# A change to a kernel

A Trainium2 kernel in raw Bass. Each change is traced through the code before it is run; then its result is given, and at the end why.

## The inputs

From the reference program:

~~~python
D_MODEL = 1024
BATCH = 1
SEQ = 256
DEPTH = 1
CHUNK = 64
PLE_DIM = 256
BRANCH_WIDTH = D_MODEL // 2
N_BRANCH = 4
SG_BLOCK = 128
SG_GROUPS = 4
SG_WIDTH = BRANCH_WIDTH
GLA_HEADS = 4
GLA_DK = 64
GLA_DV = BRANCH_WIDTH // GLA_HEADS
GLA_RANK = 16
GLA_TAU = 16.0
ATT_HEADS = 8
ATT_HD = BRANCH_WIDTH // ATT_HEADS
ATT_BAND = 9
MAX_REL = 256
REL_TABLE = CHUNK + MAX_REL
CONV_WIDTH = BRANCH_WIDTH
CONV_K = 31
D_FF = 4 * D_MODEL
EPS = 1e-6
NEG_INF = -1e30
IN_SPLITS = (SG_WIDTH, SG_WIDTH,
             GLA_HEADS * GLA_DK, GLA_HEADS * GLA_DK, GLA_HEADS * GLA_DV, GLA_HEADS * GLA_DV, GLA_RANK,
             ATT_HEADS * ATT_HD, ATT_HEADS * ATT_HD, ATT_HEADS * ATT_HD,
             CONV_WIDTH, CONV_WIDTH)
IN_COLS = 2 * SG_WIDTH + 2 * GLA_HEADS * GLA_DK + 2 * GLA_HEADS * GLA_DV + GLA_RANK + 3 * ATT_HEADS * ATT_HD + 2 * CONV_WIDTH
M_HEADS = 4
M_HEAD_DIM = 128
M_WIDTH = M_HEADS * M_HEAD_DIM
M_CONV = 4
M_CHUNK = 64
A_HEADS = 8
A_HEAD_DIM = 64
N_MOD = 6
def setup_inputs(seed=0):
    out = dict(first_inputs(seed))
    for name, value in second_inputs(seed + 1).items():
        if name != "x":
            out[name + "_2"] = value
    return out
def setup_inputs(seed=0):
    import zlib
    import numpy as np
    out = dict(_drawn_inputs(seed))
    spreads = {}
    factors = {'sg_ln_g': 4.262,
     'sg_ln_b': 8.0,
     'gla_b_a': 4.42,
     'gla_norm_g': 3.788,
     'conv_dw_b': 4.11,
     'conv_ln_g': 3.356,
     'conv_ln_b': 8.0,
     'b_gate': 8.0,
     'norm3_g': 8.0,
     'b_ple_gate': 8.0,
     'ada_b_2': 2.75,
     'norm1_g_2': 8.0,
     'norm2_g_2': 8.0,
     'normf_g_2': 26.611,
     'conv_b_2': 175.21,
     'm_norm_g_2': 31.552}
    for name, (base, spread) in spreads.items():
        noise = np.random.default_rng([zlib.crc32(name.encode()), seed]).standard_normal(out[name].shape)
        drawn = base * np.exp(spread * noise) if base else spread * noise
        out[name] = jnp.asarray(drawn.astype(out[name].dtype))
    for name, factor in factors.items():
        out[name] = (out[name] * factor).astype(out[name].dtype)
    return out
~~~

## The kernel

This version passes the check below. Parts that the changes do not touch are left out, as marked.

~~~python
from contextlib import ExitStack
import numpy as np
import concourse.bass as bass
from concourse import mybir
F32 = mybir.dt.float32
F32R = mybir.dt.float32r
I32 = mybir.dt.int32
ALU = mybir.AluOpType
ACT = mybir.ActivationFunctionType
AXX = mybir.AxisListType.X
D = 1024
T = 256
# ... lines 13 to 95 left out
    off, at = {}, 0
# ... lines 97 to 144 left out
LATE = 214
BETWEEN = {40: 3, 68: 7, 183: 5}
STEPS = {
    "r1": ([3], [4], [3, 5]),
    "xa": ([], [5, 6, 7, 9, 10], [5, 6, 7, 9]),
    "ga": ([12], [13], []),
# ... lines 151 to 159 stand in the diff
    "ada": ([], ADA, [58]),
    "sums": ([SUMS], [SUMS + 1, SUMS + 2], []),
    "r2": ([98], [96, 100, 101], [98]),
    "xb": ([], [173, 174, 175, 176, 177, 177], [174, 175, 176, 177]),
    "emb": ([], [165, 167, 169], [165, 167, 169]),
    "aw": ([173], [], []),
# ... lines 166 to 177 left out
    "mconv": ([], [*range(179, 188), 188, 188, 189], [182, 185, 188, 190]),
    "r4": ([232.5, 235], [], []),
    "x4": ([], [233, 234, 234, 234, 234, 234], [233, 234, 234, 235]),
    "zfin": ([], [235, 236, 237, 238], [236, 237]),
    "between": (list(BETWEEN), [], []),
}
# ... lines 184 to 190 stand in the diff
    def up(self, *name, by=1):
        self.n += by
        for each in (name if isinstance(name[0], tuple) else (name,)):
            self.value[each] = self.n
        return self.h, by
    def at(self, *name):
        return self.h, self.value[name] if self.fixed else 0
# ... lines 198 to 202 left out
    def wait_ge(self, h, value):
        if self.seen.get(h.name, 0) < value:
            self.seen[h.name] = value
            self.engine.wait_ge(h, value)
# ... lines 207 to 211 left out
def build(nc, A, out):
# ... lines 213 to 218 left out
    for name, after in STEPS.items():
# ... lines 220 to 228 left out
    with ctx:
# ... lines 230 to 253 left out
        nrm = sb("nrm", [128, 5 * T])
        acc, aw, std = nrm[:, 0:T], nrm[:, T:2 * T], nrm[:, 2 * T:3 * T]
        rbc, rbc2 = nrm[:, 3 * T:4 * T], nrm[:, 4 * T:5 * T]
        hv = [t512[i][:, j * T:(j + 1) * T] for i in range(2) for j in range(2)]
        banks = [ctx.enter_context(nc.psum_tensor(f"bank{i}", [128, 512], F32)) for i in range(8)]
        p1 = ExitStack()
        s1 = lambda name, shape, dt=F32: sb(name, shape, dt, p1)
# ... lines 261 to 263 left out
        TB = s1("TB", [128, 8, 384])
        bc1 = s1("bc1", [128, 1792])
        sgw = s1("sgw", [128, 4, 128])
        wa2 = s1("wa2", [16, 256])
# ... lines 268 to 270 left out
        gates = s1("gates", [128, 8, T])
        merged = s1("merged", [128, 8, T])
        u_t = merged[:, 0:4, :]
        vt = merged[:, 4:8, :].rearrange("p (a b) t -> p a (b t)", a=2)
        Yhi = [s1(f"Yhi{i}", [128, 4, T], F32R) for i in range(3)]
        Ylo = [s1(f"Ylo{i}", [128, 4, T], F32R) for i in range(3)]
        St = s1("St", [128, 4, 2, 128])
        Zhi, Zlo = (Yhi[1], Yhi[2]), (Ylo[1], Ylo[2])
        gk = s1("gk", [128, 2, 256])
        gv = s1("gv", [128, 2, 512])
        gq = s1("gq", [128, 2, T])
        gr = s1("gr", [128, 4, T])
        aT = nrm[:, 0:T]
        la = s1("la", [128, 2, 256])
        lb = s1("lb", [128, 2, 256])
        aq = s1("aq", [128, 4, T])
        ak = s1("ak", [128, 4, T])
        av = s1("av", [128, 2, 512])
        ypad = s1("ypad", [128, 4, 30 + T])
        cv = s1("cv", [128, 4, T])
        cg = s1("cg", [128, 4, T])
        dec = s1("dec", [128, 2, 4])
# ... lines 293 to 299 stand in the diff
        s2 = lambda name, shape, dt=F32: sb(name, shape, dt, p2)
        Fhi = s2("Fhi", [128, 32, T], F32R)
        Flo = s2("Flo", [128, 32, T], F32R)
        Bhi = s2("Bhi", [128, 2, T], F32R)
        arows = s2("arows", [128, 4, 768])
        s2("gap8", [128, 16])
# ... lines 306 to 316 left out
        aw2 = nrm[:, 0:2 * T]
# ... lines 318 to 373 left out
        def col(name, i=0, p=slice(0, 128)):
            return cols[p, COFF[name] + i:COFF[name] + i + 1]
        def mat(name, n=128):
            return mats[:, MATS[name]:MATS[name] + n]
        ident = mat("I")
        pairv = lambda b: b[:, :].rearrange("p (j t) -> p j t", j=2)
# ... lines 380 to 386 stand in the diff
        ar_in = signals("ar0 ar1 ar2 ar3")
        g1_in, cols_in, mats_in, bc1_in, sgw_in, wa2_in, tb_in, c_in, pos_in, pT_in, bc2_in, bg_in, stored = signals(
            "g1 cols_l mats_l bc1_l sgw_l wa2_l tb_l c_l pos_l pT_l bc2_l bg_l stored")
        hi, lo_v, mm, drained_s, drained_v = signals("hi lo_v mm drained_s drained_v")
        sq, added, summed, root, rstd = signals("sq added summed root rstd")
# ... lines 392 to 401 left out
        sg_v, sg_s, sg_pe = signals("sg_v sg_s sg_pe")
        gla_v, gla_s, gla_pe = signals("gla_v gla_s gla_pe")
        att_v, att_s, att_pe = signals("att_v att_s att_pe")
# ... lines 405 to 431 left out
        def drained(name, p):
            return (drained_s if drained_s.has(name, p) else drained_v).at(name, p)
        def sync_program(sp):
            w = Waiting(sp)
            def load_slab(s):
                if s >= NRAW:
                    w.wait_ge(*hi.at(s - NRAW))
                    w.wait_ge(*low(s - NRAW))
                sp.dma_start(raw[:, s % NRAW, :], A["stream"][s]).then_inc(*raw_in[s % NRAW].up(s, by=16))
            def fetch(n):
                if n < NADA:
                    if n >= 4:
                        w.wait_ge(*ada_v.at(n - 4))
                    else:
                        w.wait_ge(*gla_s.at("hi", 3))
                        w.wait_ge(*gla_v.at("lo", 3))
# ... lines 448 to 458 left out
            def rope():
                for n, p in enumerate(ROPE):
                    w.wait_ge(*drained("aqk", p))
# ... lines 462 to 469 left out
            for q, c in enumerate(XTILES):
                sp.dma_start(H[:, c, :], A["xT"][:, c, :]).then_inc(*x_in[q].up("in", by=16))
                load_slab(q)
            load_slab(3)
            sp.dma_start(cols[:, 8:NCOL], A["cols"][:, 8:NCOL]).then_inc(*cols_in.up("in", by=16))
            load_slab(4)
            load_slab(5)
            sp.dma_start(mats[:, :], A["mats"]).then_inc(*mats_in.up("in", by=16))
            load_slab(6)
            for name in NAMES:
                if name == "gt1":
                    w.wait_ge(*gla_pe.at("o", 1))
                    w.wait_ge(*gla_v.at("lo", 3))
# ... lines 483 to 487 left out
                if name == "gq":
                    sp.dma_start(TB[:, :, :], A["TB"]).then_inc(*tb_in.up("in", by=16))
                if name == "ff1":
                    w.wait_ge(*mm.at("wo", 3))
                    sp.dma_start(posi, A["pos"]).then_inc(*pos_in.up("in", by=16))
                    sp.dma_start(pT, A["pT"]).then_inc(*pT_in.up("in", by=16))
                if name == "mq0":
# ... lines 495 to 497 left out
                    sp.dma_start(bgates[:, :], A["cols"][0:8, at:at + 1].rearrange("c o -> o c").broadcast_to([128, 8]),
                                 allow_slow_non_contiguous=True
                                 ).then_inc(*bg_in.up("in", by=16))
                    sp.dma_start(bc2[:, :], A["bc2"]).then_inc(*bc2_in.up("in", by=16))
                for what, n in EVENTS[name]:
# ... lines 503 to 510 left out
                    if n == 7:
                        sp.dma_start(bc1[:, :], A["bc1"]).then_inc(*bc1_in.up("in", by=16))
                        sp.dma_start(sgw[:, :, :], A["sgw"]).then_inc(*sgw_in.up("in", by=16))
                        sp.dma_start(wa2[:, :], A["wa2"]).then_inc(*wa2_in.up("in", by=16))
            for h in range(2):
                for q in range(2):
                    at = slice(4 * q, 4 * q + 4)
                    w.wait_ge(*out_v.at(h, q))
                    sp.dma_start(out[:, at, TOK[h]], H[:, at, TOK[h]]).then_inc(*stored.up(h, q, by=16))
            w.wait_ge(*stored.at(1, 1))
        def tensor_program(pe):
# ... lines 522 to 532 left out
            def r1():
                w.wait_ge(*ones_v.at("set"))
                w.wait_ge(*added.at("r1", 4))
                for tt in range(2):
                    i = pe.matmul(banks[5][:, tt:tt + 1], t512[0][:, tt * 128:tt * 128 + 128], ones[:, 0:1],
                                  start=True, stop=True)
                i.then_inc(*summed.up("r1c"))
                pe.matmul(banks[3][:, 0:T], ones[:, :], t512[0][:, 0:T], start=True, stop=True
# ... lines 541 to 547 stand in the diff
                              ).then_inc(*conv_pe.up(tag))
                    yield
            def ga():
                w.wait_ge(*mats_in.at("in"))
                for tt in range(2):
                    w.wait_ge(*ga_s.at("rows", tt))
                    i = pe.transpose(banks[6][0:16, tt * 128:tt * 128 + 128], gat[:, tt, :], ident)
                i.then_inc(*gla_pe.up("ga"))
                yield
            def sg():
                for gp in range(2):
                    b = banks[(4, 7)[gp]]
                    w.wait_ge(*sgm_g.at("set"))
                    w.wait_ge(*sg_v.at("done", 1))
                    w.wait_ge(*drained("gv", 1))
# ... lines 563 to 569 left out
            def gla():
# ... lines 571 to 578 left out
                w.wait_ge(*gla_v.at("la"))
# ... lines 580 to 588 left out
                w.wait_ge(*drained("gv", 1))
                w.wait_ge(*gla_v.at("kd"))
                w.wait_ge(*gla_s.at("dec"))
                for c in range(4):
                    tt, ps = c // 2, slice(64 * (c % 2), 64 * (c % 2) + 64)
                    b = banks[(5, 6, 7, 4)[c]]
                    if c == 2:
                        w.wait_ge(*sg_v.at("add", 1, 1))
# ... lines 597 to 601 left out
                w.wait_ge(*drained("gq", 0))
                w.wait_ge(*gla_v.at("state", 3))
                for pr in range(2):
                    for c in range(4):
                        at = slice(pr * 256 + c * 64, pr * 256 + c * 64 + 64)
                        for hf in range(2):
                            hs = slice(64 * hf, 64 * hf + 64)
                            i = pe.matmul(banks[(6, 5)[hf]][:, at], St[hs, c, pr, :],
                                          gq[hs, pr, c * 64:(c + 1) * 64], start=True, stop=True)
                            if (pr, c) == (1, 3):
                                i.then_inc(*gla_pe.up("o", hf))
                yield
                for hf in range(2):
                    if hf:
                        w.wait_ge(*gla_s.at("root", 0))
                    w.wait_ge(*gla_s.at("sq", hf))
                    pe.matmul(banks[7][:, :], ones[:, :], scr[:, 0:512], start=True, stop=True
# ... lines 619 to 659 stand in the diff
                w.wait_ge(*ada_v.at(NADA - 1))
                w.wait_ge(*att_s.at("p", 3, 1))
                for j in range(6):
                    i = pe.transpose(banks[6 + j // 4][:, j % 4 * 128:j % 4 * 128 + 128],
                                     aacc[:, j * 128:j * 128 + 128], ident)
                i.then_inc(*ada_pe.up("turned"))
# ... lines 666 to 673 left out
            def normed():
                w.wait_ge(*added.at("A", 4))
                w.wait_ge(*drained("mq1", 1))
# ... lines 677 to 679 left out
            def ifg_task():
                w.wait_ge(*drained("mq1", 0))
# ... lines 682 to 688 left out
                for tt in range(2):
                    i = pe.transpose(b[:, 128 + tt * 128:256 + tt * 128], rc2[:, tt, :], ident)
                i.then_inc(*ifg_pe.up("rows"))
                yield
            def mlstm():
                for hp in range(2):
                    for i in range(2):
                        b = banks[3 + i]
                        w.wait_ge(*drained("mva", 1))
                        w.wait_ge(*drained("mvb", 1))
# ... lines 699 to 720 left out
                    for i in range(2):
# ... lines 722 to 724 left out
                        pe.matmul(b[:, 0:256], mv[:, 0, vs], Wt[:, i, 0:256], start=True, stop=False,
                                  skip_group_check=True)
                        pe.matmul(b[:, 128:256], mv[:, 1, vs], Wt[:, i, 256:384], start=False, stop=True,
                                  skip_group_check=True).then_inc(*ml_pe.up("h", hp, i))
# ... lines 729 to 736 left out
            def att2():
                for hp in range(4):
                    w.wait_ge(*rope_v.at("done", hp // 2))
                    w.wait_ge(*rope_v.at("done", 2 + hp // 2))
                    for hf in range(2):
                        hs = slice(64 * hf, 64 * hf + 64)
# ... lines 743 to 745 left out
                        pe.matmul(b[:, 0:128], a8[hs, hp, 0:128], a8[hs, 4 + hp, 0:128], start=True, stop=True)
                        pe.matmul(b[:, 128:384], a8[hs, hp, 128:256], a8[hs, 4 + hp, 0:256], start=True, stop=True
                                  ).then_inc(*att2_pe.up("s", hp, hf))
                    yield
                    for hf in range(2):
                        b, sp = banks[5 + hf], pbuf2[hf][0]
                        w.wait_ge(*att2_v.at("w", hp, hf))
                        for j in range(3):
                            i = pe.transpose(b[:, j * 128:(j + 1) * 128], sp[:, j * 128:(j + 1) * 128], ident)
                        i.then_inc(*att2_pe.up("t", hp, hf))
                    yield
                    w.wait_ge(*drained("av2", 1))
# ... lines 758 to 761 left out
                    for hf in range(2):
                        h, pt = 2 * hp + hf, pbuf2[hf][1]
                        o = banks[7][64 * hf:64 * hf + 64, 0:T]
                        w.wait_ge(*att2_s.at("p", hp, hf))
                        pe.matmul(o, av2[:, 0, h * 64:(h + 1) * 64], pt[:, 0:256], start=True, stop=False,
                                  skip_group_check=True)
                        pe.matmul(o[:, 128:256], av2[:, 1, h * 64:(h + 1) * 64], pt[:, 256:384], start=False,
                                  stop=True, skip_group_check=True).then_inc(*att2_pe.up("o", hp, hf))
# ... lines 770 to 777 left out
            tasks = {"between": between(), "ga": ga(), "r1": r1(), "r4": r4(), "conv": conv(), "sg": sg(), "gla": gla(), "att": att(), "sums": sums(), "r2": r2(),
                     "A": normed(), "aw": weighted(), "ifg": ifg_task(), "mlstm": mlstm(), "att2": att2()}
            def ready(name, k):
                if name in UNNORMED:
                    w.wait_ge(*xh_s.at(k))
                    w.wait_ge(*xh_v.at(k))
                    return Yhi[1 + k // 4][:, k % 4, :], Ylo[1 + k // 4][:, k % 4, :]
                if name == "br0":
                    w.wait_ge(*sg_s.at("hi", k // 2))
                    w.wait_ge(*sg_v.at("lo", k // 2))
                    return Yhi[0][:, k, :], Ylo[0][:, k, :]
                if name == "br1":
                    w.wait_ge(*gla_s.at("hi", k))
                    w.wait_ge(*gla_v.at("lo", k))
                    return Yhi[2][:, k, :], Ylo[2][:, k, :]
                if name == "br3":
                    w.wait_ge(*conv_s.at("hi", k))
# ... lines 795 to 802 stand in the diff
                    w.wait_ge(*merge_s.at(*of))
                    w.wait_ge(*merge_v.at("lo", *of))
                    return Zhi[k // 4][:, k % 4, :], Zlo[k // 4][:, k % 4, :]
                if name in ("ff1", "pg"):
                    of = {"ff1": "wo", "pg": "ff2"}[name]
                    w.wait_ge(*ga_s.at(of, k))
# ... lines 809 to 814 left out
                if name == "ple":
                    w.wait_ge(*emb_s.at("hi"))
                    w.wait_ge(*emb_v.at("lo"))
# ... lines 818 to 824 left out
                if name == "pa":
                    w.wait_ge(*att2_s.at("hi", k))
                    w.wait_ge(*att2_v.at("lo", k))
                    return Yahi[:, k, :], Yalo[:, k, :]
                if name == "pm":
                    w.wait_ge(*ml_s.at("hi", k))
                    w.wait_ge(*ml_v.at("lo", k))
                    return Ymhi[:, k, :], Ymlo[:, k, :]
                if name == "wo2":
                    w.wait_ge(*merge2_s.at(k // 2))
                    w.wait_ge(*merge2_v.at("lo", k // 2))
# ... lines 836 to 857 left out
            def bank(name, p):
                if (name, p) in ASIDE:
                    return banks[ASIDE[name, p]]
                if len(held) >= 3:
                    w.wait_ge(*drained(*held[-3]))
                held.append((name, p))
                return banks[(len(held) - 1) % 3]
            def weights(n=1):
                nonlocal u
                s, o = u // SLAB, u % SLAB
                if o == 0:
                    w.wait_ge(*hi.at(s))
# ... lines 870 to 877 left out
            def first_product(name):
# ... lines 879 to 882 left out
                for k in range(K):
# ... lines 884 to 888 left out
                    w.wait_ge(*(hi.at(s) if s else hi.at("half", k)))
# ... lines 890 to 907 left out
            for name in NAMES[1:]:
# ... lines 909 to 913 left out
                if kind == "T":
                    bs = [bank(name, tt) for tt in range(2)]
                    for k in range(K):
                        xh, xl = ready(name, k)
                        wh, wl = weights(PLAN[name][4] // 128)
                        if name in BESIDE:
                            first, n = BESIDE[name]
                            w.wait_ge(*hi.at(first))
# ... lines 922 to 937 left out
                for p in range(-(-m // 2)):
# ... lines 939 to 949 left out
                    for k in range(K):
                        xh, xl = ready(name, k)
                        for j in range(nt):
                            wh, wl = weights()
                            last = k == K - 1 and j == nt - 1
                            pe.matmul(os[j], wh, xl, start=k == 0 and (wide or j == 0), stop=False,
                                      skip_group_check=not wide)
                            pe.matmul(os[j], wl, xh, start=False, stop=False, skip_group_check=not wide)
                            i = pe.matmul(os[j], wh, xh, start=False, stop=k == K - 1 if wide else last,
                                          skip_group_check=not wide)
# ... lines 960 to 981 left out
        def vector_program(v):
# ... lines 983 to 1007 left out
            def reciprocal(tag, dst):
                w.wait_ge(*root.at(tag))
                v.reciprocal(dst, std).then_inc(*rstd.up(tag))
# ... lines 1011 to 1070 left out
            def conv():
# ... lines 1072 to 1093 left out
                for ct in range(4):
                    w.wait_ge(*conv_v.at("tap", 30, ct))
                    v.tensor_tensor(cv[:, ct, :], cv[:, ct, :], mu, ALU.subtract).then_inc(*conv_v.up("cent", ct))
# ... lines 1097 to 1103 left out
                v.reciprocal(rs, cg[:, 2, :]).then_inc(*conv_v.up("rs"))
# ... lines 1105 to 1108 left out
                for ct in range(4):
                    w.wait_ge(*conv_s.at("hi", ct))
                    v.tensor_tensor(Ylo[0][:, ct, :], ypad[:, ct, 0:T], Yhi[0][:, ct, :].bitcast(F32), ALU.subtract
                                    ).then_inc(*conv_v.up("lo", ct))
                    yield
            def sg():
                x, minus = [vt[:, tt, :] for tt in range(2)], stat[:, 12:14]
                w.wait_ge(*drained_s.at("v", 1))
                v.tensor_scalar(minus, stat[:, 0:2], -1.0 / 512, None, ALU.mult).then_inc(*sg_v.up("mean"))
                yield
                w.wait_ge(*sg_s.at("sd"))
                v.reciprocal(stat[:, 6:8], stat[:, 4:6]).then_inc(*sg_v.up("r"))
                w.wait_ge(*bc1_in.at("in"))
                for tt in range(2):
                    w.wait_ge(*sg_v.at("mean"))
                    v.scalar_tensor_tensor(out=x[tt], in0=x[tt], scalar=minus[:, tt:tt + 1], in1=bc1[:, 256:768],
                                           op0=ALU.add, op1=ALU.mult).then_inc(*sg_v.up("scaled", tt))
                    w.wait_ge(*sg_v.at("r"))
                    w.wait_ge(*sg_v.at("scaled", tt))
                    v.scalar_tensor_tensor(out=x[tt], in0=x[tt], scalar=stat[:, 6 + tt:7 + tt], in1=bc1[:, 768:1280],
                                           op0=ALU.mult, op1=ALU.add).then_inc(*sg_v.up("done", tt))
                    yield
                o = [scr[:, gp * 512:(gp + 1) * 512] for gp in range(2)]
                for gp in range(2):
                    w.wait_ge(*sg_pe.at(gp))
                    for n in range(2):
                        bv = banks[(4, 7)[gp]][:, :].rearrange("p (g n i) -> p g n i", g=2, n=2)[:, :, n, :]
                        ov = o[gp].rearrange("p (g n i) -> p g n i", g=2, n=2)[:, :, n, :]
                        bias = bc1[:, 1280 + gp * 256:1280 + gp * 256 + 256].rearrange("p (g i) -> p g i", g=2)
                        v.tensor_tensor(ov, bv, bias, ALU.add).then_inc(*sg_v.up("add", gp, n))
                    yield
                for gp in range(2):
                    w.wait_ge(*sg_v.at("add", gp, 1))
                    w.wait_ge(*drained("u", gp))
                    v.tensor_tensor(o[gp], o[gp], flat(u_t, gp), ALU.mult).then_inc(*sg_v.up("mul", gp))
                    yield
                for gp in range(2):
                    w.wait_ge(*sg_s.at("hi", gp))
                    v.tensor_tensor(flat(Ylo[0], gp), o[gp], flat(Yhi[0], gp).bitcast(F32), ALU.subtract
                                    ).then_inc(*sg_v.up("lo", gp))
# ... lines 1149 to 1153 left out
            def gla():
                w.wait_ge(*bc1_in.at("in"))
                w.wait_ge(*gla_pe.at("z"))
                for tt in range(2):
                    i = v.tensor_tensor(la[:, tt, :], banks[5][:, tt * 256:(tt + 1) * 256], bc1[:, 0:256], ALU.add)
                    i.then_inc(*gla_v.up("z", tt))
                yield
                w.wait_ge(*gla_s.at("abs"))
                w.wait_ge(*gla_v.at("z", 1))
                v.tensor_scalar(la[:, :, :], la[:, :, :], 0.0, None, ALU.min).then_inc(*gla_v.up("min"))
                yield
                w.wait_ge(*gla_v.at("min"))
                w.wait_ge(*gla_s.at("ln"))
                v.tensor_tensor(la[:, :, :], la[:, :, :], lb[:, :, :], ALU.subtract).then_inc(*gla_v.up("la"))
                yield
                w.wait_ge(*gla_s.at("x"))
                w.wait_ge(*drained("gk", 1))
                v.tensor_tensor(lb[:, :, :], lb[:, :, :], gk[:, :, :], ALU.mult).then_inc(*gla_v.up("kd"))
                yield
                for c in range(4):
                    b = banks[(5, 6, 7, 4)[c]]
                    w.wait_ge(*gla_pe.at("c", c))
                    if c:
                        w.wait_ge(*gla_s.at("dec"))
                        w.wait_ge(*gla_v.at("state", c - 1))
                    for pr in range(2):
                        for hf in range(2):
                            hs = slice(64 * hf, 64 * hf + 64)
# ... lines 1182 to 1187 left out
                    i.then_inc(*gla_v.up("state", c))
                    if c % 2:
                        yield
                for hf in range(2):
                    b, s, o = banks[(6, 5)[hf]], scr[:, 0:512], scr[:, 512:1024]
                    w.wait_ge(*gla_s.at("root", hf))
                    v.reciprocal(s, s).then_inc(*gla_v.up("r", hf))
                    w.wait_ge(*gla_v.at("r", hf))
                    v.tensor_tensor(o, b[:, :], s, ALU.mult).then_inc(*gla_v.up("o", hf))
                    w.wait_ge(*gla_v.at("o", hf))
                    w.wait_ge(*drained("gr", 1))
                    for pr in range(2):
                        h = 2 * pr + hf
                        v.scalar_tensor_tensor(out=gr[:, h, :], in0=o[:, pr * 256:(pr + 1) * 256],
                                               scalar=col("glag", h), in1=gr[:, h, :], op0=ALU.mult, op1=ALU.mult
                                               ).then_inc(*gla_v.up("w", h))
                    yield
                    for pr in range(2):
                        h = 2 * pr + hf
                        w.wait_ge(*gla_s.at("hi", h))
                        v.tensor_tensor(Ylo[2][:, h, :], gr[:, h, :], Yhi[2][:, h, :].bitcast(F32), ALU.subtract
                                        ).then_inc(*gla_v.up("lo", h))
                    yield
            def scores(hp, bank0, buf, st, bias, v_, s_, pe_, scale=None):
                for hf in range(2):
                    w.wait_ge(*pe_.at("s", hp, hf))
                    if hp:
                        w.wait_ge(*pe_.at("t", hp - 1, hf))
                    if scale is None:
                        i = v.tensor_tensor(buf[hf][0], banks[bank0 + hf][:, 0:384], bias(2 * hp + hf), ALU.add)
                    else:
                        i = v.scalar_tensor_tensor(out=buf[hf][0], in0=banks[bank0 + hf][:, 0:384], scalar=scale,
                                                   in1=bias(2 * hp + hf), op0=ALU.mult, op1=ALU.add)
                    i.then_inc(*v_.up("add", hp, hf))
                for hf in range(2):
                    w.wait_ge(*v_.at("add", hp, hf))
                    for j, x, y in TT:
                        v.tensor_reduce(st[:, 8 * hf + j:8 * hf + j + 1], buf[hf][0][:, x:y], AXX, ALU.max
                                        ).then_inc(*v_.up("max", hp, hf, j))
                for hf in range(2):
                    w.wait_ge(*v_.at("max", hp, hf, 1))
                    v.tensor_scalar(st[:, 8 * hf + 2:8 * hf + 4], st[:, 8 * hf:8 * hf + 2], -1.0, None, ALU.mult
                                    ).then_inc(*v_.up("n", hp, hf))
            def weigh(hp, buf, st, v_, s_):
                for hf in range(2):
                    w.wait_ge(*s_.at("x", hp, hf))
                    v.reciprocal(st[:, 8 * hf + 6:8 * hf + 8], st[:, 8 * hf + 4:8 * hf + 6]
                                 ).then_inc(*v_.up("r", hp, hf))
                for hf in range(2):
                    w.wait_ge(*v_.at("r", hp, hf))
                    for j, x, y in TT:
                        i = v.tensor_scalar(buf[hf][0][:, x:y], buf[hf][0][:, x:y],
                                            st[:, 8 * hf + 6 + j:8 * hf + 7 + j], None, ALU.mult)
# ... lines 1241 to 1254 stand in the diff
                    scores(hp, 5, pbuf2, stat3, lambda h: mat("CM", 384), att2_v, att2_s, att2_pe, 0.125)
                    yield
                    weigh(hp, pbuf2, stat3, att2_v, att2_s)
                    yield
                    w.wait_ge(*att2_s.at("hi", hp))
                    v.tensor_tensor(Yalo[:, hp, :], t512[1 - hp % 2][:, 0:T], Yahi[:, hp, :].bitcast(F32),
                                    ALU.subtract).then_inc(*att2_v.up("lo", hp))
# ... lines 1262 to 1304 left out
            def sums():
                w.wait_ge(*ada_pe.at("turned"))
# ... lines 1307 to 1391 left out
            def ifg_task():
# ... lines 1393 to 1398 left out
                v.tensor_tensor(lf[:, :, :], rcol[:, :, :], lf[:, :, :], ALU.subtract).then_inc(*ifg_v.up("lf"))
# ... lines 1400 to 1408 left out
                v.tensor_tensor(pick[:, :], ident[:, 0:4], ident[:, 32:36], ALU.add).then_inc(*ifg_v.up("pick"))
# ... lines 1410 to 1414 left out
            def mlstm():
# ... lines 1416 to 1423 left out
                for hp in range(2):
# ... lines 1425 to 1448 left out
                    for i in HF:
                        w.wait_ge(*ml_s.at("w", hp, i))
                        w.wait_ge(*ml_pe.at("qk", hp, i))
                        for j, x, y in TT:
                            k = v.scalar_tensor_tensor(out=Wp[:, i, x:y], in0=banks[3 + i][:, x:y], scalar=sc,
                                                       in1=Wt[:, i, x:y], op0=ALU.mult, op1=ALU.mult,
                                                       accum_out=mst[:, i, 8 + j:9 + j])
# ... lines 1456 to 1760 left out
                    v.tensor_tensor(Blo[:, :, :], pT, Bhi[:, :, :].bitcast(F32), ALU.subtract).then_inc(*emb_v.up("lo"))
# ... lines 1762 to 1785 left out
            def first_low(k):
                w.wait_ge(*x_in[(k > 0) + (k > 3)].at("in"))
                w.wait_ge(*xh_s.at(k))
                scaled_low(k % 4, col("n1g", k), Yhi[1 + k // 4], Ylo[1 + k // 4], k).then_inc(*xh_v.up(k))
            for q in range(2):
                first_low(q)
                c = slice(q * 512, q * 512 + 512)
                w.wait_ge(*hi.at("half", q))
# ... lines 1794 to 1822 left out
        def scalar_program(a):
            w = Waiting(a)
            highs = set()
            def high_part(s):
# ... lines 1827 to 1832 left out
                if name := beside(s):
                    x, y = narrow(name, s, raw[:, s % NRAW, :], joined[name][0])
                    a.activation(y, x, ACT.Copy).then_inc(*hi.up(s))
                    return
                a.activation(whi[:, s % NHL, :], raw[:, s % NRAW, :], ACT.Copy).then_inc(*hi.up(s))
            def square(tag, p, t):
                a.activation(t, H[:, 2 * p:2 * p + 2, :], ACT.Square).then_inc(*sq.up((tag, p)))
            def square_root(tag, b):
                w.wait_ge(*cols_in.at("in"))
                w.wait_ge(*summed.at(tag))
                a.activation(std, banks[b][:, 0:T], ACT.Sqrt, scale=1.0 / D, bias=col("eps")).then_inc(*root.up(tag))
            def split_x(m_, s_, hi_):
                for k in range(8):
                    w.wait_ge(*m_.at(k))
                    a.activation(hi_(k), hv[k % 4], ACT.Copy).then_inc(*s_.up(k))
                    if k % 2:
                        yield
            def split_shifted(shift, m_, s_):
                for k in range(8):
                    w.wait_ge(*m_.at(k))
                    a.activation(Ahi[:, k, :], hv[k % 4], ACT.Identity, bias=shift(k)).then_inc(*s_.up(k))
                    if k % 2:
                        yield
            def r1():
# ... lines 1857 to 1862 left out
                for p in range(2):
                    w.wait_ge(*rstd.at("r1c"))
                    w.wait_ge(*mm.at("v", p))
                    a.activation(vt[:, p, :], main["v", p][:, :], ACT.Gelu_apprx_tanh, scale=stat[:, 10 + p:11 + p],
                                 accum_out=stat[:, p:p + 1]).then_inc(*drained_s.up(("v", p)))
# ... lines 1868 to 1870 left out
            def conv():
                w.wait_ge(*conv_pe.at("mean"))
                a.activation(cg[:, 0, :], banks[3][:, 0:T], ACT.Copy, scale=1.0 / 512).then_inc(*conv_s.up("mu"))
# ... lines 1874 to 1881 left out
                for ct in range(4):
# ... lines 1883 to 1886 left out
                    a.activation(Yhi[0][:, ct, :], ypad[:, ct, 0:T], ACT.Copy).then_inc(*conv_s.up("hi", ct))
                    yield
            def sg():
                for tt in range(2):
                    w.wait_ge(*sg_v.at("mean"))
                    a.activation(scr[:, 512 * tt:512 * tt + 512], vt[:, tt, :], ACT.Square, bias=stat[:, 12 + tt:13 + tt],
                                 accum_out=stat[:, 2 + tt:3 + tt]).then_inc(*sg_s.up("sq", tt))
# ... lines 1894 to 1897 left out
                for gp in range(2):
                    w.wait_ge(*sg_v.at("mul", gp))
                    a.activation(flat(Yhi[0], gp), scr[:, gp * 512:(gp + 1) * 512], ACT.Copy
                                 ).then_inc(*sg_s.up("hi", gp))
                    yield
            def gla():
                w.wait_ge(*gla_v.at("z", 1))
# ... lines 1905 to 1907 left out
                a.activation(lb[:, :, :], lb[:, :, :], ACT.Exp, scale=-1.0).then_inc(*gla_s.up("exp"))
                yield
                w.wait_ge(*gla_s.at("exp"))
                a.activation(lb[:, :, :], lb[:, :, :], ACT.Ln, bias=1.0).then_inc(*gla_s.up("ln"))
                yield
                w.wait_ge(*gla_pe.at("U"))
                a.activation(lb[:, :, :], banks[5][:, :], ACT.Exp, scale=1.0 / 16).then_inc(*gla_s.up("x"))
                w.wait_ge(*gla_pe.at("IND"))
                a.activation(dec[:, :, :], banks[6][:, 0:8], ACT.Exp, scale=1.0 / 16).then_inc(*gla_s.up("dec"))
                yield
                for hf in range(2):
                    w.wait_ge(*gla_pe.at("o", hf))
                    w.wait_ge(*(gla_v.at("o", 0) if hf else sg_v.at("lo", 1)))
# ... lines 1921 to 1923 left out
                    a.activation(scr[:, 0:512], banks[7][:, :], ACT.Sqrt, scale=1.0 / 128, bias=col("eps")
                                 ).then_inc(*gla_s.up("root", hf))
                    yield
                    for pr in range(2):
                        h = 2 * pr + hf
                        w.wait_ge(*gla_v.at("w", h))
                        a.activation(Yhi[2][:, h, :], gr[:, h, :], ACT.Copy).then_inc(*gla_s.up("hi", h))
                    if hf:
                        yield
            def exps(hp, buf, st, v_, s_):
                for hf in range(2):
                    w.wait_ge(*v_.at("n", hp, hf))
                    for j, x, y in TT:
                        i = a.activation(buf[hf][0][:, x:y], buf[hf][0][:, x:y], ACT.Exp,
                                         bias=st[:, 8 * hf + 2 + j:8 * hf + 3 + j],
                                         accum_out=st[:, 8 * hf + 4 + j:8 * hf + 5 + j])
                    i.then_inc(*s_.up("x", hp, hf))
            def turned(hp, bank0, buf, s_, pe_):
                for hf in range(2):
                    w.wait_ge(*pe_.at("t", hp, hf))
                    if hp:
# ... lines 1945 to 1957 stand in the diff
                    exps(hp, pbuf2, stat3, att2_v, att2_s)
                    yield
                    turned(hp, 5, pbuf2, att2_s, att2_pe)
                    yield
                    t = t512[1 - hp % 2][:, 0:T]
                    if hp >= 2:
                        w.wait_ge(*att2_v.at("lo", hp - 2))
                    w.wait_ge(*att2_pe.at("o", hp, 1))
                    a.activation(t, banks[7][:, 0:T], ACT.Identity, bias=col("bav", hp)).then_inc(*att2_s.up("o", hp))
                    w.wait_ge(*att2_s.at("o", hp))
                    a.activation(Yahi[:, hp, :], t, ACT.Copy).then_inc(*att2_s.up("hi", hp))
                    yield
            def trig():
                for dst, shift, name in ((sinT, 0.0, "sin"), (cosT, float(np.float32(np.pi / 2)), "cos")):
                    w.wait_ge(*trig_v.at("angle", shift))
                    for q in range(4):
                        r = slice(32 * q, 32 * q + 32)
# ... lines 1975 to 2019 left out
            def ifg_task():
# ... lines 2021 to 2023 left out
                a.activation(lf[:, :, :], lf[:, :, :], ACT.Exp, scale=-1.0).then_inc(*ifg_s.up("exp"))
                yield
                w.wait_ge(*ifg_s.at("exp"))
                a.activation(lf[:, :, :], lf[:, :, :], ACT.Ln, bias=1.0).then_inc(*ifg_s.up("ln"))
                a.activation(onesr[:, :], ones[:, :], ACT.Copy).then_inc(*ifg_s.up("ones"))
                yield
                w.wait_ge(*ifg_pe.at("rows"))
                a.activation(rrow[:, :], banks[3][:, 128:384], ACT.Copy).then_inc(*ifg_s.up("rhi"))
                yield
            def mlstm():
                for hp in range(2):
# ... lines 2035 to 2039 left out
                    for i in range(2):
                        w.wait_ge(*ml_v.at("f", hp, i))
                        a.activation(mst[:, i, 6:8], mst[:, i, 4:6], ACT.Exp).then_inc(*ml_s.up("f", hp, i))
                    yield
                    for i in range(2):
                        w.wait_ge(*ml_pe.at("t", hp, i))
                        a.activation(Wt[:, i, :], banks[3 + i][:, 0:384], ACT.Copy).then_inc(*ml_s.up("p", hp, i))
# ... lines 2047 to 2050 left out
                    for i in range(2):
# ... lines 2052 to 2054 left out
                        a.activation(nhi[:, i, :], hsc[:, i, 0, :], ACT.Copy).then_inc(*ml_s.up("nhi", hp, i))
# ... lines 2056 to 2061 left out
                    for i in range(2):
                        h = 2 * hp + i
                        w.wait_ge(*ml_v.at("y", h))
                        a.activation(Ymhi[:, h, :], hsc[:, i, 1, :], ACT.Copy).then_inc(*ml_s.up("hi", h))
# ... lines 2066 to 2087 left out
            def zfin():
# ... lines 2089 to 2095 left out
                a.activation(flat(Uhi, 0), sg_[:, 0, :], ACT.Copy).then_inc(*xu_s.up(0))
# ... lines 2097 to 2100 left out
            def gain(tag, p, of):
                w.wait_ge(*(drained_v if tag == "wo" else res_v).at(tag, p))
                for k in (2 * p, 2 * p + 1):
                    a.activation(Ahi[:, k, :], H[:, k, :], ACT.Copy, scale=col(of, k)).then_inc(*ga_s.up((tag, k)))
            def ahead(tag, p, g, hi_):
# ... lines 2106 to 2108 left out
                for k in (2 * p, 2 * p + 1):
                    if (tag, p) == ("pg", 3):
                        w.wait_ge(*res_v.at(tag, p, k - 6))
                    a.activation(hi_[:, k, 0:T], H[:, k, :], ACT.Copy, scale=g(k)).then_inc(*ah_s.up((tag, k)))
            def shift(tag, src, hi_):
                for c in (T, T + 1):
                    a.activation(hi_[:, :, c], src, ACT.Copy).then_inc(*shift_s.up(tag, c))
# ... lines 2116 to 2452 left out
~~~

## The check

Each version is built for the chip and then run in the instruction-level simulator with its race detector on. The run must end, and the outputs must be finite and agree with the reference within bounds. A version can fail by a data race, a semaphore race, a deadlock, NaN or inf, wrong values, a read of memory that it has not written, or a refusal by the build. The simulator fills memory that was never written with NaN and refuses most reads of bytes that still belong to an earlier tile.

## Change 1, to the kernel above

~~~diff
--- before.py
+++ after.py
@@ -151,9 +151,9 @@
     "sg": ([15, 15], [9, 12, 13, 16, 17, 22, 24, 25, 26], [10, 23, 24]),
     "gla": ([19, 26, 28, 32, 34, 39], [20, 22, 24, 27, 29, 30, 36, 38, 41, 43],
             [20, 21, 22, 26, 33, 34, 37, 39, 42]),
-    "att": ([44, 49, 50.5, 50.5, 55, 56, 56, 61, 62.5, 62.5, 67, 68],
-            [n for h in range(4) for n in (45 + 6 * h, 47 + 6 * h, 51 + 6 * h)],
-            [n for h in range(4) for n in (45 + 6 * h, 49 + 6 * h, 50 + 6 * h)]),
+    "att": ([44, 50, 52.5, 52.5, 58, 60.5],
+            [45, 46, 48, 49, 54, 54, 55, 56, 57, 62],
+            [45, 46, 50, 52, 54, 55, 58, 60]),
     "conv": ([73, 78.5], [*(n for n in range(18, 70) if n not in (36, 41, 63, 64)), 72, 75, 76, 79, 80, 81, 82, 83],
              [73, 75, 78, 79, 80, 81, 82]),
     "trig": ([], [98, 100, 102, 104, 106, 108], [104, 110]),
@@ -184,7 +184,7 @@
 WARM = 11
 TOK = (slice(0, 128), slice(128, 256))
 XTILES = (slice(0, 1), slice(1, 4), slice(4, 8))
-TAPS = [3] * 13 + [4] * 2 + [5] * 3 + [3, 2] + [1] * 10 + [2] * 7 + [3] * 11
+TAPS = [3] * 13 + [4] * 2 + [5] * 3 + [3, 2] + [1] * 10 + [3, 4, 3, 3, 1, 1, 1, 1] + [3] * 10
 class Signal:
     def __init__(self, h):
         self.h, self.n, self.value, self.fixed = h, 0, {}, False
@@ -293,7 +293,7 @@
         stat = s1("stat", [128, 16])
         scr = s1("scr", [128, 1024])
         P1 = s1("P1", [128, 2, 384])
-        stat2 = s1("stat2", [128, 16])
+        stat2 = s1("stat2", [128, 2, 16])
         gat = s1("gat", [128, 2, 16])
         p1.close()
         p2 = ExitStack()
@@ -380,7 +380,7 @@
         flat = lambda t, p: t[:, 2 * p:2 * p + 2, :].rearrange("p a t -> p (a t)")
         half = lambda j: slice(j * T, (j + 1) * T)
         TT = ((0, 0, 128), (1, 128, 384))
-        pbuf = [(P1[:, 0, :], nrm[:, T:T + 384]), (P1[:, 1, :], nrm[:, T + 384:T + 768])]
+        heads = [[P1[:, 0, :], P1[:, 1, :]], [nrm[:, T:T + 384], nrm[:, T + 384:T + 768]]]
         pbuf2 = [(P3[:, 0, 0, :], P3[:, 0, 1, :]), (P3[:, 1, 0, :], P3[:, 1, 1, :])]
         raw_in = signals(" ".join(f"raw{i}" for i in range(NRAW)))
         x_in = signals("x0 x1 x2")
@@ -541,7 +541,7 @@
                           ).then_inc(*summed.up("r1"))
                 yield
             def conv():
-                w.wait_ge(*att_v.at("lo", 3))
+                w.wait_ge(*att_v.at("lo", 1))
                 for n, tag in enumerate(("mean", "var")):
                     w.wait_ge(*conv_v.at("sum", tag))
                     pe.matmul(banks[3][:, 0:T], ones[:, :], scr[:, n * 512:n * 512 + T], start=True, stop=True
@@ -619,41 +619,44 @@
                               ).then_inc(*gla_pe.up("n", hf))
                     yield
             def att():
-                for hp in range(4):
-                    for hf in range(2):
-                        hs = slice(64 * hf, 64 * hf + 64)
-                        b = banks[4 + hf]
-                        w.wait_ge(*drained("aq", hp // 2))
-                        w.wait_ge(*drained("ak", hp // 2))
-                        if hp:
-                            w.wait_ge(*att_v.at("add", hp - 1, hf))
-                        else:
-                            w.wait_ge(*sg_v.at("add", 0, 1))
-                            w.wait_ge(*gla_v.at("o", 1))
-                        pe.matmul(b[:, 0:128], aq[hs, hp, 0:128], ak[hs, hp, 0:128], start=True, stop=True)
-                        pe.matmul(b[:, 128:384], aq[hs, hp, 128:256], ak[hs, hp, 0:256], start=True, stop=True
-                                  ).then_inc(*att_pe.up("s", hp, hf))
-                    yield
-                    for hf in range(2):
-                        b, sp = banks[6 + hf], pbuf[hf][0]
-                        w.wait_ge(*att_v.at("w", hp, hf))
-                        if hp:
-                            w.wait_ge(*att_s.at("p", hp - 1, hf))
-                        for j in range(3):
-                            i = pe.transpose(b[:, j * 128:(j + 1) * 128], sp[:, j * 128:(j + 1) * 128], ident)
-                        i.then_inc(*att_pe.up("t", hp, hf))
+                w.wait_ge(*sg_v.at("add", 0, 1))
+                w.wait_ge(*gla_v.at("o", 1))
+                for g in range(2):
+                    w.wait_ge(*drained("aq", g))
+                    w.wait_ge(*drained("ak", g))
+                    for q in range(2):
+                        hp = 2 * g + q
+                        for hf in range(2):
+                            hs = slice(64 * hf, 64 * hf + 64)
+                            b = banks[4 + 2 * q + hf]
+                            if g:
+                                w.wait_ge(*att_s.at("p", hp - 2, hf))
+                            pe.matmul(b[:, 0:128], aq[hs, hp, 0:128], ak[hs, hp, 0:128], start=True, stop=True)
+                            pe.matmul(b[:, 128:384], aq[hs, hp, 128:256], ak[hs, hp, 0:256], start=True, stop=True
+                                      ).then_inc(*att_pe.up("s", hp, hf))
+                    yield
+                    for q in (1, 0):
+                        hp = 2 * g + q
+                        for hf in range(2):
+                            b, p = banks[4 + 2 * q + hf], heads[q][hf]
+                            w.wait_ge(*att_v.at("w", hp, hf))
+                            for j in range(3):
+                                i = pe.transpose(b[:, j * 128:(j + 1) * 128], p[:, j * 128:(j + 1) * 128], ident)
+                            i.then_inc(*att_pe.up("t", hp, hf))
                     yield
                     w.wait_ge(*drained("av", 1))
-                    if hp:
-                        w.wait_ge(*att_v.at("lo", hp - 1))
-                    for hf in range(2):
-                        h, pt = 2 * hp + hf, pbuf[hf][1]
-                        o = banks[3][64 * hf:64 * hf + 64, 0:T]
-                        w.wait_ge(*att_s.at("p", hp, hf))
-                        pe.matmul(o, av[:, 0, h * 64:(h + 1) * 64], pt[:, 0:256], start=True, stop=False,
-                                  skip_group_check=True)
-                        pe.matmul(o[:, 128:256], av[:, 1, h * 64:(h + 1) * 64], pt[:, 256:384], start=False,
-                                  stop=True, skip_group_check=True).then_inc(*att_pe.up("o", hp, hf))
+                    if g:
+                        w.wait_ge(*att_v.at("lo", 1))
+                    for q in (1, 0):
+                        hp = 2 * g + q
+                        for hf in range(2):
+                            h, pt = 2 * hp + hf, heads[q][hf]
+                            o = banks[3][64 * hf:64 * hf + 64, q * T:(q + 1) * T]
+                            w.wait_ge(*att_s.at("p", hp, hf))
+                            pe.matmul(o, av[:, 0, h * 64:(h + 1) * 64], pt[:, 0:256], start=True, stop=False,
+                                      skip_group_check=True)
+                            pe.matmul(o[:, 128:256], av[:, 1, h * 64:(h + 1) * 64], pt[:, 256:384], start=False,
+                                      stop=True, skip_group_check=True).then_inc(*att_pe.up("o", hp, hf))
                     yield
             def sums():
                 w.wait_ge(*mats_in.at("in"))
@@ -795,8 +798,8 @@
                     w.wait_ge(*conv_v.at("lo", k))
                     return Yhi[0][:, k, :], Ylo[0][:, k, :]
                 if name == "br2":
-                    w.wait_ge(*att_s.at("hi", k))
-                    w.wait_ge(*att_v.at("lo", k))
+                    w.wait_ge(*att_s.at("hi", k // 2))
+                    w.wait_ge(*att_v.at("lo", k // 2))
                     return Yhi[1][:, k, :], Ylo[1][:, k, :]
                 if name == "wo":
                     of = (3, k - 6) if k >= 6 else (k // 2,)
@@ -1241,14 +1244,41 @@
                     i.then_inc(*v_.up("w", hp, hf))
             def att():
                 w.wait_ge(*tbm_g.at("set"))
-                for hp in range(4):
-                    scores(hp, 4, pbuf, stat2, lambda h: TB[:, h, :], att_v, att_s, att_pe)
-                    yield
-                    weigh(hp, pbuf, stat2, att_v, att_s)
-                    yield
-                    w.wait_ge(*att_s.at("hi", hp))
-                    v.tensor_tensor(Ylo[1][:, hp, :], banks[3][:, 0:T], Yhi[1][:, hp, :].bitcast(F32), ALU.subtract
-                                    ).then_inc(*att_v.up("lo", hp))
+                for g in range(2):
+                    for q in range(2):
+                        hp, st = 2 * g + q, stat2[:, q, :]
+                        for hf in range(2):
+                            w.wait_ge(*att_pe.at("s", hp, hf))
+                            if g:
+                                w.wait_ge(*att_pe.at("o", hp - 2, hf))
+                            v.tensor_tensor(heads[q][hf], banks[4 + 2 * q + hf][:, 0:384], TB[:, 2 * hp + hf, :], ALU.add
+                                            ).then_inc(*att_v.up("add", hp, hf))
+                        for hf in range(2):
+                            w.wait_ge(*att_v.at("add", hp, hf))
+                            for j, x, y in TT:
+                                v.tensor_reduce(st[:, 8 * hf + j:8 * hf + j + 1], heads[q][hf][:, x:y], AXX, ALU.max
+                                                ).then_inc(*att_v.up("max", hp, hf, j))
+                        for hf in range(2):
+                            w.wait_ge(*att_v.at("max", hp, hf, 1))
+                            v.tensor_scalar(st[:, 8 * hf + 2:8 * hf + 4], st[:, 8 * hf:8 * hf + 2], -1.0, None, ALU.mult
+                                            ).then_inc(*att_v.up("n", hp, hf))
+                        yield
+                    for q in range(2):
+                        hp, st = 2 * g + q, stat2[:, q, :]
+                        for hf in range(2):
+                            w.wait_ge(*att_s.at("x", hp, hf))
+                            v.reciprocal(st[:, 8 * hf + 6:8 * hf + 8], st[:, 8 * hf + 4:8 * hf + 6]
+                                         ).then_inc(*att_v.up("r", hp, hf))
+                        for hf in range(2):
+                            w.wait_ge(*att_v.at("r", hp, hf))
+                            for j, x, y in TT:
+                                i = v.tensor_scalar(heads[q][hf][:, x:y], heads[q][hf][:, x:y],
+                                                    st[:, 8 * hf + 6 + j:8 * hf + 7 + j], None, ALU.mult)
+                            i.then_inc(*att_v.up("w", hp, hf))
+                        yield
+                    w.wait_ge(*att_s.at("hi", g))
+                    v.tensor_tensor(flat(Ylo[1], g), banks[3][:, :], flat(Yhi[1], g).bitcast(F32), ALU.subtract
+                                    ).then_inc(*att_v.up("lo", g))
                     yield
             def att2():
                 for hp in range(4):
@@ -1945,13 +1975,26 @@
                         w.wait_ge(*pe_.at("o", hp - 1, hf))
                     a.activation(buf[hf][1], banks[bank0 + hf][:, 0:384], ACT.Copy).then_inc(*s_.up("p", hp, hf))
             def att():
-                for hp in range(4):
-                    exps(hp, pbuf, stat2, att_v, att_s)
-                    yield
-                    turned(hp, 6, pbuf, att_s, att_pe)
-                    yield
-                    w.wait_ge(*att_pe.at("o", hp, 1))
-                    a.activation(Yhi[1][:, hp, :], banks[3][:, 0:T], ACT.Copy).then_inc(*att_s.up("hi", hp))
+                for g in range(2):
+                    for q in range(2):
+                        hp, st = 2 * g + q, stat2[:, q, :]
+                        for hf in range(2):
+                            w.wait_ge(*att_v.at("n", hp, hf))
+                            for j, x, y in TT:
+                                i = a.activation(heads[q][hf][:, x:y], heads[q][hf][:, x:y], ACT.Exp,
+                                                 bias=st[:, 8 * hf + 2 + j:8 * hf + 3 + j],
+                                                 accum_out=st[:, 8 * hf + 4 + j:8 * hf + 5 + j])
+                            i.then_inc(*att_s.up("x", hp, hf))
+                        yield
+                    for q in (1, 0):
+                        hp = 2 * g + q
+                        for hf in range(2):
+                            w.wait_ge(*att_pe.at("t", hp, hf))
+                            a.activation(heads[q][hf], banks[4 + 2 * q + hf][:, 0:384], ACT.Copy
+                                         ).then_inc(*att_s.up("p", hp, hf))
+                    yield
+                    w.wait_ge(*att_pe.at("o", 2 * g, 1))
+                    a.activation(flat(Yhi[1], g), banks[3][:, :], ACT.Copy).then_inc(*att_s.up("hi", g))
                     yield
             def att2():
                 for hp in range(4):
~~~

### Trace

1. The hunks in order.
   - `STEPS["att"]`: new step lists for PE (6 entries), vector (10) and scalar (8).
   - `TAPS`: the per-step counts of conv taps are rearranged.
   - `stat2` grows from [128, 16] to [128, 2, 16].
   - `pbuf` becomes `heads`: `heads[0]` in `P1`, `heads[1]` in `nrm[:, 256:640]` and `nrm[:, 640:1024]`.
   - PE `conv`: the wait moves from `("lo", 3)` to `("lo", 1)`.
   - PE `att`: head pairs two at a time, banks 4 to 7 for scores and transposes, bank 3 all 512 columns for the output.
   - `ready("br2")`: index `k // 2`.
   - Vector `att`: `scores` and `weigh` are written out per group `g`, with one `lo` per group.
   - Scalar `att`: exps, copies back into `heads`, one `hi` per group.

2. Do the step lists match the yields? PE yields three times per `g`, 6 in all. Vector yields 2 + 2 + 1 = 5 per `g`, 10 in all. Scalar yields 2 + 1 + 1 = 4 per `g`, 8 in all. The lists hold 6, 10 and 8, so they agree.

3. Does `TAPS` still cover the taps? Before: 39 + 8 + 15 + 5 + 10 + 14 + 33 = 124 = 31 × 4, in 48 entries. After: 39 + 8 + 15 + 5 + 10 + 17 + 30 = 124, in 13 + 2 + 3 + 2 + 10 + 8 + 10 = 48 entries. The conv list still has 52 − 4 = 48 tap steps. Closed.

4. `stat2` grows by 64 bytes per partition, a small growth. For `st = stat2[:, q, :]` the columns run to 8·1 + 8 = 16, inside the row. Every column read (0..1 by the `tensor_scalar` for `n`, 2..3 by exp, 4..5 by the reciprocal, 6..7 by the scaling) is written earlier in the same trip. Closed.

5. Banks 4 to 7 at `g = 0`: are the earlier readers finished? PE waits `sg_v.at("add", 0, 1)` and `gla_v.at("o", 1)`. Bank 7 was read by scalar for `root 1`, which vector awaits before `r 1` and `o 1`. Banks 6 and 5 were read at `o 0` and `o 1`. Bank 4 held state chunk 3, read before the `o` loop, and bank 7's `sg` part was read at `add 1, 1`, awaited by PE at `c == 2`. These close with the two waits.

6. Scores and transposes share a bank: transposes for `hp` go to `banks[4 + 2 * q + hf]`, where its scores lay. PE waits `att_v.at("w", hp, hf)`, after `add` has read the scores. At `g = 1` the scores wait `att_s.at("p", hp - 2, hf)`, the copy that read the transposes. The bank cycle is ordered.

7. In-place `heads`: scalar's copy overwrites `heads[q][hf]` after `att_pe.at("t", hp, hf)`, so the transposes have read it. At `g = 1` vector overwrites it after `att_pe.at("o", hp - 2, hf)`, so the product has read it. Closed. Whether an earlier user of `nrm[:, 256:1024]` can still be reading at vector's new first write depends on r1 lines left out; nothing printed shows a late reader.

8. `sums` on PE waits `att_s.at("p", 3, 1)` and writes banks 6 and 7. The copy order is now 3 then 2, so this count no longer covers pair 2. Pair 3 has q = 1, banks 6 and 7, exactly the pair of banks overwritten; pair 2 uses 4 and 5. It closes.

9. Bank 3 output: columns `q * T:(q + 1) * T`, two halves of partitions, four products per group. PE emits q = 1 first and then q = 0, so the last increment is `o(2 * g, 1)`. Scalar waits `att_pe.at("o", 2 * g, 1)`, the last. `flat(Yhi[1], g)` holds tiles 2g and 2g + 1, matching columns 0:256 and 256:512. `br2` with `k // 2` reads the matching group. Vector's `lo` waits `att_s.at("hi", g)`, so the two readers of bank 3 are ordered.

10. Bank 3 reuse at `g = 1`: does PE wait for the right event? The line is `if g: w.wait_ge(*att_v.at("lo", 1))`. The only producers are `att_v.up("lo", g)` with g = 0 and 1. The old wait named `hp - 1`, the preceding trip; the new key is a group, and `("lo", 1)` is the group now being computed.

11. Count `att_v`. Per pair: 2 `add`, 4 `max`, 2 `n`, 2 `r`, 2 `w` = 12. Per group: 24 + 1 `lo` = 25. So `("lo", 0)` is 25, and `("lo", 1)` is 25 + 24 + 1 = 50. Before its `o` products of g = 1, PE needs att_v ≥ 50.

12. Can 50 be reached without PE? After both `w` loops of g = 1 the count is 49. The 50th increment sits on vector's subtraction, behind `w.wait_ge(*att_s.at("hi", 1))`. That `hi` is issued by scalar behind `att_pe.at("o", 2, 1)`. And `o(2, 1)` is incremented by the last matmul after PE's wait in step 10. The cycle is PE `o` → vector `lo 1` → scalar `hi 1` → PE `o`.

13. Could the wait be skipped by `Waiting`? `wait_ge` drops a wait only if `seen` is already at least that value. PE's largest earlier att_v wait is `w(2, 1)` or `w(3, 1)`, at most 49. Nothing drops the 50. `at` returns the stored `self.value[name]` once fixed, and an unfixed pass gives 0, so no missing-name error hides it. The Trainium skill's debugging page names an unsatisfiable set of semaphore waits as a usual cause of a kernel-level hang, which is this shape.

14. The remaining place: PE `conv` waits `("lo", 1)`, count 50, before writing bank 3. There it is the correct last event, but PE never gets past step 10's wait to reach it. The first group is unaffected, because `if g` skips the wait at g = 0.

15. Weighing: the printed accesses of banks, `heads` and `stat2` are ordered, and the unseen r1 use of `nrm` gives only a doubt. The circular wait of steps 10 to 13 holds on every schedule, since all three links are explicit waits. The forecast is that PE, vector and scalar stop in the second attention group and the run does not end.

Verdict before the run: it deadlocks (chance of passing: 2 in 100).

### Result

The version deadlocked.

~~~text
DeadlockException: Deadlock detected!
simulate(): machine quiescent with 8 timeline(s) still parked — deadlock:
  Core 0: PE waits for DVE, DVE waits for PE.
  Core 0: PE is stuck at I-2748 (EventSemaphore, just before kernel.py:656): att_v (Sem172) is 49 and must be >= 50. DVE I-10003 (TensorTensor, kernel.py:1280) would add 1, but comes 9 instructions after I-9986, where DVE is stuck.
  Core 0: DVE is stuck at I-9986 (EventSemaphore, just before kernel.py:1598): mm (Sem127) is 64 and must be >= 65. PE I-2773 (Matmult, kernel.py:961) would add 1, but comes 21 instructions after I-2748, where PE is stuck; 243 more instructions would add to it.
  Core 0: ACT is stuck at I-12243 (Activation, kernel.py:1997): att_pe (Sem174) is 20 and must be >= 24. PE I-2750 (Matmult, kernel.py:658) would add 1, but comes 2 instructions after I-2748, where PE is stuck; 3 more instructions would add to it.
  Core 0: SP is stuck at I-269 (EventSemaphore, just before kernel.py:440): hi (Sem125) is 66 and must be >= 67. ACT I-12249 (Activation, kernel.py:1867) would add 1, but comes 4 instructions after I-12243, where ACT is stuck; 232 more instructions would add to it.
  Core 0: PL is stuck at I-13577 (EventSemaphore, just before kernel.py:2375): mm (Sem127) is 64 and must be >= 176. PE I-2773 (Matmult, kernel.py:961) would add 1, but comes 21 instructions after I-2748, where PE is stuck; 243 more instructions would add to it.
~~~

## Why change 1 failed

Another version passed the same check. Against the failing version:

~~~diff
--- before.py
+++ after.py
@@ -646,7 +646,7 @@
                     yield
                     w.wait_ge(*drained("av", 1))
                     if g:
-                        w.wait_ge(*att_v.at("lo", 1))
+                        w.wait_ge(*att_v.at("lo", 0))
                     for q in (1, 0):
                         hp = 2 * g + q
                         for hf in range(2):
~~~

In group `g = 1` the tensor program does `w.wait_ge(*att_v.at("lo", 1))` before its products into bank 3. Each group adds 24 counts plus one `lo` to `att_v`, so `("lo", 1)` is 50 and the count before it is 49, as the message prints.

The 50th increment is the vector subtraction, which waits for `att_s.at("hi", 1)`. Scalar issues that only after `att_pe.at("o", 2, 1)`, and those products follow the tensor wait. The message shows this as `att_pe` at 20 against 24: 12 for group 0, then 4 `s` and 4 `t`, with 4 `o` missing.

DVE is printed parked earlier, on `mm` at 64 against 65, nine instructions before the `att_v` increment. The matmul that would raise `mm` comes 21 instructions after PE's stuck point, so this closes the printed cycle sooner.

The repair names `("lo", 0)`, value 25, which comes with the second reader of group 0's bank 3; PE has by then waited for `w(3, 1)`, 49, so `Waiting` drops this wait. That removes the cycle, a cure; the reuse is ordered by the wait for `w(3, 1)`, which vector raises after `lo` 0. The rule comes from the code: no engine may wait for an increment that depends on its own later instruction. A chip would hang too (not run): the skill page on hangs lists unsatisfiable semaphore waits.

The trace in hindsight. The forecast was right, by the real cause. Steps 10 to 13 decided it, and their counts of 49 and 50 agree with the message. Steps 1 to 14 hold; step 15 is loose on where vector stops.

Step 12 names the `hi` link, which the code has; the message shows DVE stopped earlier, at the `mm` wait just before kernel.py:1598, outside vector's `att`, so that second link was not traced. Step 7 rested on left-out users of `nrm`; the passing version, which keeps that buffer, leaves no reported race there. That pass likewise supports steps 5, 6, 8 and 9 in the simulator only.

To carry over. When a per-pair loop becomes a per-group loop, recompute each wait's key per trip: a wait guarding buffer reuse must name an event that comes after the earlier readers have finished, and its increment must not depend on what this trip issues after the wait.
